# A change to a kernel

A Trainium2 kernel in Tile. Each change is traced through the code before it is run; then its result is given, and at the end why.

## The inputs

From the reference program:

~~~python
D_MODEL = 1024
BATCH = 1
SEQ = 512
DEPTH = 1
RET_HEADS = D_MODEL // 256
RET_QK_DIM = D_MODEL
RET_V_DIM = 2 * D_MODEL
RET_HEAD_QK = RET_QK_DIM // RET_HEADS
RET_HEAD_V = RET_V_DIM // RET_HEADS
RET_CHUNK = 128
ROPE_BASE = 10000.0
GN_EPS = 1e-5
CONV_DIM = D_MODEL
CONV_WIDTH = 31
LN_EPS = 1e-5
RMS_EPS = 1e-6
IN_SPLITS = (RET_QK_DIM, RET_QK_DIM, RET_V_DIM, RET_V_DIM, CONV_DIM, CONV_DIM, CONV_DIM, D_MODEL, D_MODEL)
IN_WIDTH = sum(IN_SPLITS)
MEM_LEN = 256
EPS = 1e-6
HEAD_DIM = 64
ATTN_WIDTH = D_MODEL // 2
ATTN_Q_HEADS = ATTN_WIDTH // HEAD_DIM
ATTN_KV_HEADS = 2
ATTN_REP = ATTN_Q_HEADS // ATTN_KV_HEADS
KV_WIDTH = ATTN_KV_HEADS * HEAD_DIM
WINDOW = 128
ATTN_BLOCK = 128
SGU_WIDTH = D_MODEL - ATTN_WIDTH
SGU_GROUP_DIM = 64
SGU_GROUPS = SGU_WIDTH // SGU_GROUP_DIM
SGU_CHUNK = 128
IN_WIDTH_2 = ATTN_WIDTH + 2 * KV_WIDTH + 2 * SGU_WIDTH
X_HEADS = 4
X_HEAD_DIM = D_MODEL // X_HEADS
N_GROUPS = 4
EXPERTS_PER_GROUP = 8
TOP_K = 2
MOE_BLOCK = 256
def setup_inputs(seed=0):
    out = dict(first_inputs(seed))
    for name, value in second_inputs(seed + 1).items():
        if name != "x":
            out[name + "_2"] = value
    return out
def setup_inputs(seed=0):
    import zlib
    import numpy as np
    out = dict(_drawn_inputs(seed))
    spreads = {}
    factors = {'conv_b': 4.25,
     'conv_ln_g': 4.19,
     'conv_ln_b': 8.0,
     'post_norm_g': 3.744,
     'q_norm_2': 2.953,
     'attn_sinks_2': 4.419,
     'sgu_norm_2': 4.14,
     'out_norm_sgu_2': 2.86,
     'norm_cross_2': 6.414,
     'norm_mem_2': 5.247,
     'cq_norm_2': 5.503,
     'ck_norm_2': 5.935,
     'norm_ffn_2': 8.0}
    for name, (base, spread) in spreads.items():
        noise = np.random.default_rng([zlib.crc32(name.encode()), seed]).standard_normal(out[name].shape)
        drawn = base * np.exp(spread * noise) if base else spread * noise
        out[name] = __import__('jax').numpy.asarray(drawn.astype(out[name].dtype))
    for name, factor in factors.items():
        out[name] = (out[name] * factor).astype(out[name].dtype)
    return out
~~~

## The kernel

This version passes the check below. Parts that the changes do not touch are left out, as marked.

~~~python
import math
from collections import deque
from contextlib import ExitStack
import numpy as np
import concourse.bass as bass
import concourse.tile as tile
from concourse import mybir
F32 = mybir.dt.float32
F32R = mybir.dt.float32r
I32 = mybir.dt.int32
BF16 = mybir.dt.bfloat16
U32 = mybir.dt.uint32
AF = mybir.ActivationFunctionType
OP = mybir.AluOpType
AX = mybir.AxisListType
PSUM = bass.MemoryType.PSUM
DRAM = bass.MemoryType.DRAM
T, D = 512, 1024
KT = D // 128
NT = T // 128
TWO_PI = 2.0 * math.pi
PI_C1 = 6.28125
PI_C2 = round((TWO_PI - PI_C1) * 2.0 ** 19) / 2.0 ** 19
PI_C3 = TWO_PI - PI_C1 - PI_C2
PI_F = 3.1415925
C_TRI, C_SGU, C_BAND, C_IOTA, C_FREQ, C_M0, C_M1, C_RR, C_E32, C_PIX, C_G32, C_PAD = (
    0, 128, 256, 512, 576, 577, 578, 580, 644, 676, 678, 710)
C_N = 750
CAP = 64
# ... lines 30 to 53 left out
V_SPEC = [("pre_norm_g", 8), ("conv_b", 8), ("conv_ln_g", 8), ("conv_ln_b", 8), ("norm_mem_2", 8),
          ("b_ada", 24), ("ck_norm_2", 2), ("c", 8), ("post_norm_g", 8), ("norm_ffn_2", 8)]
V_OFF = {}
# ... lines 57 to 60 left out
V_N = _o
R_SPEC = ["q_norm_2", "k_norm_2", "attn_sinks_2", "sgu_norm_2", "cq_norm_2"]
# ... lines 63 to 78 left out
class Ring:
    def __init__(self):
        self.slots, self.i = [], 0
    def add(self, *tiles):
        self.slots.append(tiles)
    def next(self):
        self.i += 1
        t = [p.tile(shape, dtype, name=name) for p, name, shape, dtype in self.slots[(self.i - 1) % len(self.slots)]]
        return t if len(t) > 1 else t[0]
def build(tc, I, out):
    nc = tc.nc
    V, A, G, PE = nc.vector, nc.scalar, nc.gpsimd, nc.tensor
    es = ExitStack()
    def pool(name, **kw):
        return tc.tile_pool(name=name, bufs=kw.pop("bufs", 1), reuse_waits="tile", **kw)
# ... lines 94 to 96 left out
    dp = es.enter_context(tc.tile_pool(name="scratch", bufs=1, space=DRAM))
    sp = es.enter_context(pool("small", bufs=4))
    wp = es.enter_context(pool("wring"))
    def ps():
        return pp.tile([128, 512], F32, name="ps")
    psx = [ps]
    raws, wsp = Ring(), Ring()
    RAW, HALF = [128, 4, 512], [128, 1024]
    for j in range(3):
        raws.add((wp, f"raw{j}", RAW, F32))
    def wsp_add(*pn):
        wsp.add(*[(p, n, HALF, F32R) for p, n in pn])
    for j in range(4):
        wsp_add((wp, f"wh{j}"), (wp, f"wl{j}"))
    def mm(o, l, r, start, stop):
        PE.matmul(o, l, r, start=start, stop=stop)
    def mm3(o, ah, al, bh, bl, start, stop):
        mm(o, al, bh, start, False)
        mm(o, ah, bl, False, False)
        mm(o, ah, bh, False, stop)
    def split(hi, lo, src, E=V):
        A.copy(hi, src)
        E.tensor_sub(lo, src, hi.bitcast(F32))
    bgq = deque()
    def bg(n):
        for _ in range(n):
            if bgq:
                bgq.popleft()()
    def wload(parts, k0, nk=4):
        r = raws.next()
        c = 0
        for ap in parts:
            n = ap.shape[1]
            nc.sync.dma_start(r[:, :nk, c:c + n],
                              ap[k0 * 128:(k0 + nk) * 128, :].rearrange("(k p) n -> p k n", p=128))
            c += n
        return r, c
    def wsplit(src, n=512, E=V):
        w = [t.rearrange("p (k n) -> p k n", k=2)[:, :, :n] for t in wsp.next()]
        split(w[0], w[1], src, E)
        return w
    lo_engine = [V]
    def chunks(parts, kt):
        for k0 in range(0, kt, 4):
            r, n = wload(parts, k0)
            for s in range(2):
                yield k0 + 2 * s, *wsplit(r[:, 2 * s:2 * s + 2, :n], n, lo_engine[0]), n
# ... lines 144 to 156 left out
    def proj_a(parts, xh, xl, kt, nbg=0, tiles=NT):
        b = [ps() for _ in range(tiles)]
        for k0, wh, wl, n in chunks(parts, kt):
            for m in range(tiles):
                c = slice(m * 128, m * 128 + 128)
                for j in range(2):
                    k = k0 + j
                    mm3(b[m][:, :n], xh[:, k, c], xl[:, k, c], wh[:, j, :n], wl[:, j, :n], k == 0, k == kt - 1)
            bg(nbg)
        return b
    cst = cp.tile([128, C_N], F32, name="cst")
    ident = cp.tile([128, 128], F32, name="ident")
    nc.scalar.dma_start(ident, I["ident"])
    mhalf = cp.tile([128, 32], F32, name="mhalf")
    V.memset(mhalf, -0.5)
    onesf = cp.tile([128, 128], F32, name="onesf")
    V.memset(onesf, 1.0)
    def rstd(o, ss, n, eps):
        V.tensor_scalar(o, ss, 1.0 / n, eps, OP.mult, OP.add)
        w = o.shape[1]
        G.tensor_tensor(o, o, mhalf[:, :w], op=OP.pow)
    def transpose(o, i):
        PE.transpose(o, i, ident[:i.shape[0], :i.shape[0]])
    p1 = ExitStack()
    hp = p1.enter_context(pool("h"))
    hH = hp.tile([128, KT, T], F32R, name="hH")
    hL = hp.tile([128, KT, T], F32R, name="hL")
    cosT = hp.tile([128, T], F32, name="cosT")
    sinT = hp.tile([128, T], F32, name="sinT")
    kscr = dp.tile([128, 2048], F32, name="kscr")
    vscr = dp.tile([128, 2048], F32, name="vscr")
    xscr = dp.tile([T, D], F32, name="xscr")
    slots = [dp.tile([CAP * 32, 2], F32, name=f"slots{m}") for m in range(NT)]
    p0 = ExitStack()
    zp = p0.enter_context(pool("p0", side="right"))
    memt = zp.tile([128, 2, D], F32, name="memt")
    for m in range(2):
        nc.sync.dma_start(memt[:, m, :], I["mem_2"][0, m * 128:(m + 1) * 128, :])
    vec = cp.tile([128, V_N], F32, name="vec")
    nc.scalar.dma_start(vec, I["vec"])
    def vcol(n, j):
        o = V_OFF[n] + j
        return vec[:, o:o + 1]
    junk = zp.tile([128, D], F32, name="junk")
    mH = zp.tile([128, KT, 256], F32R, name="mH")
    mL = zp.tile([128, KT, 256], F32R, name="mL")
    def mem_transposes(k2):
        b = ps()
        for j in range(2):
            for m in range(2):
                transpose(b[:, j * 256 + m * 128:j * 256 + m * 128 + 128],
                          memt[:, m, (2 * k2 + j) * 128:(2 * k2 + j + 1) * 128])
        return b
    def mem_features(k2, b):
        for j in range(2):
            k = 2 * k2 + j
            s = slice(j * 256, j * 256 + 256)
            A.activation(mH[:, k, :], b[:, s], AF.Copy, scale=vcol("norm_mem_2", k))
            V.scalar_tensor_tensor(mL[:, k, :], b[:, s], vcol("norm_mem_2", k), mH[:, k, :].bitcast(F32),
                                   op0=OP.mult, op1=OP.subtract)
    ssm = sp.tile([128, 2], F32, name="ssm")
    rsm = sp.tile([128, 2], F32, name="rsm")
    rsm2 = sp.tile([128, 2], F32, name="rsm2")
    def mem_scales():
        for m in range(2):
            A.activation(junk, memt[:, m, :], AF.Square, accum_out=ssm[:, m:m + 1])
        rstd(rsm, ssm, D, 1e-6)
        V.tensor_mul(rsm2, rsm, rsm)
    xt = zp.tile([128, NT, D], F32, name="xt")
    def x_load(m):
        nc.sync.dma_start(xt[:, m, :], I["x"][0, m * 128:(m + 1) * 128, :])
    ssx = sp.tile([128, 4], F32, name="ssx")
    rsx = sp.tile([128, 4], F32, name="rsx")
    adar = {}
    def ada_load(j, q):
        r = zp.tile([128, 4, 512], F32, name="adar", bufs=3)
        for i in range(2):
            c = i * D + j * 256
            nc.sync.dma_start(r[:, :, i * 256:i * 256 + 256],
                              I["w_ada"][0, q * 512:q * 512 + 512, c:c + 256].rearrange("(k p) n -> p k n", p=128))
        adar[j, q] = r
    ada_loads = deque((j, q) for j in range(4) for q in range(2))
    def ada_next(n):
        for _ in range(n):
            if ada_loads:
                ada_load(*ada_loads.popleft())
    def features(j):
        macc = zp.tile([128, 512], F32, name="macc", bufs=2)
# ... lines 245 to 257 left out
        modc = sp.tile([128, 4], F32, name="modc")
# ... lines 259 to 261 left out
        msc = sp.tile([128, 2], F32, name="msc")
        V.scalar_tensor_tensor(msc, modc[:, 2:], 1.0, vec[:, pg:pg + 2], op0=OP.add, op1=OP.mult)
        for i in range(2):
# ... lines 265 to 268 left out
            h32 = zp.tile([128, T], F32, name="h32", bufs=2)
# ... lines 270 to 279 left out
        def load(k0):
            if nraw[0] == 0:
                r = raws.next()
                for s in (0, 2):
                    nc.sync.dma_start(r[:, s:s + 2], w[s * 128:s * 128 + 256, :].rearrange("(k p) n -> p k n", p=128))
            else:
                r, n = wload([w], k0)
            nraw[0] += 1
            if nraw[0] > 1 and early:
                early.popleft()()
            return r
# ... lines 291 to 303 left out
    def key_norm(bk):
        ss = sp.tile([128, 4], F32, name="ssk")
# ... lines 306 to 309 left out
        rs = sp.tile([128, 4], F32, name="rsk")
# ... lines 311 to 315 left out
        for m in range(2):
            kn = zp.tile([128, 2, 256], F32, name="kn", bufs=2)
# ... lines 318 to 321 left out
    def key_store(nb, kns):
        kS = zp.tile([128, 2, 2, 256], F32, name="kS")
        for m in range(2):
            b = ps()
            for h in range(2):
                for dt in range(2):
                    transpose(b[:, (dt * 2 + h) * 128:(dt * 2 + h) * 128 + 128], kns[m][:, h, dt * 128:dt * 128 + 128])
            for dt in range(2):
                A.activation(kS[:, :, dt, m * 128:m * 128 + 128],
                             b[:, dt * 256:dt * 256 + 256].rearrange("p (h t) -> p h t", h=2),
                             AF.Copy, scale=vcol("ck_norm_2", dt))
        G.dma_start(kscr[:, nb * 1024:nb * 1024 + 1024], kS.rearrange("p a b c -> p (a b c)"))
    def value_store(nb, bv):
        for m in range(2):
            vS = zp.tile([128, 512], F32, name="vS", bufs=2)
            A.activation(vS, bv[m], AF.Copy, scale=rsm[:, m:m + 1])
            G.dma_start(vscr[:, m * D + nb * 512:m * D + nb * 512 + 512], vS)
    ck, cv_ = I["w_ck_2"], I["w_cv_2"]
    EN = mybir.EngineType
# ... lines 341 to 358 left out
    W = I["w_in"][0]
# ... lines 360 to 363 left out
    pos = zp.tile([128, T], I32, name="pos")
    nc.sync.dma_start(pos, I["positions"].to_broadcast([128, T]))
    ang = zp.tile([128, T], F32, name="ang")
    V.tensor_copy(ang, pos)
    V.tensor_scalar(ang, ang, cst[:, C_FREQ:C_FREQ + 1], None, OP.mult)
    nn = zp.tile([128, T], F32, name="nn")
# ... lines 370 to 378 left out
    cw = hp.tile([128, KT, 31], F32, name="cw")
# ... lines 380 to 383 left out
    ya = yp.tile([128, KT, T], F32, name="ya")
    p3 = ExitStack()
    rp = p3.enter_context(pool("ret", side="right"))
    ascr = dp.tile([128, KT, T], F32, name="ascr")
    csum = yp.tile([128, T], F32, name="csum")
    def conv_half(hf):
        bu = proj_b([W[:, 7168 + hf * 512:7168 + hf * 512 + 512]], hH, hL, KT) if hf else conv_gate
        sg = rp.tile([128, NT, 512], F32, name="zs")
# ... lines 392 to 394 left out
        for m in range(4):
            k = hf * 4 + m
            ap = rp.tile([128, 30 + T], F32, name=f"apad{m}")
# ... lines 398 to 400 left out
            def tap(j, k=k, ap=ap, st=st):
                if j == 0:
                    st["o"] = rp.tile([128, T], F32, name="cvo", bufs=2)
                    V.tensor_scalar(st["o"], ap[:, 0:T], cw[:, k, 0:1], vcol("conv_b", k), OP.mult, OP.add)
                else:
                    V.scalar_tensor_tensor(st["o"], ap[:, j:j + T], cw[:, k, j:j + 1], st["o"], op0=OP.mult, op1=OP.add)
                if j == 30:
                    if k == 0:
                        V.tensor_copy(csum, st["o"])
                    else:
                        V.tensor_add(csum, csum, st["o"])
                    G.dma_start(ascr[:, k, :], st["o"])
            for j in range(31):
                bgq.append(lambda j=j, tap=tap: tap(j))
    def transposes(h, y):
        yH = rp.tile([128, 4, T], F32R, name="yH")
        yL = rp.tile([128, 4, T], F32R, name="yL")
        for it in range(NT):
            b = ps()
            for f in range(4):
                transpose(b[:, f * 128:f * 128 + 128], y[it][:, f * 128:f * 128 + 128])
            s = slice(it * 128, it * 128 + 128)
            bb = b.rearrange("p (f t) -> p f t", f=4)
            A.copy(yH[:, :, s], bb)
            V.tensor_sub(yL[:, :, s], bb, yH[:, :, s].bitcast(F32))
        return yH, yL
    def ret_out(h, yH, yL, nbg):
        for nb in range(2):
            b = proj_b([I["w_ret_out"][0, h * 512:(h + 1) * 512, nb * 512:nb * 512 + 512]], yH, yL, 4, nbg)
            for m in range(4):
                k = nb * 4 + m
                if h == 0:
                    A.copy(ya[:, k, :], b[m])
                else:
                    V.tensor_add(ya[:, k, :], b[m], ya[:, k, :])
    NBG = 4
    conv_half(0)
    prev = None
    for h in range(4):
        dec = rp.tile([128, T], F32, name="dec", bufs=1)
# ... lines 441 to 445 left out
        for a in range(2):
            rH = rp.tile([128, 2, T], F32R, name=f"rH{a}")
            rL = rp.tile([128, 2, T], F32R, name=f"rL{a}")
            for s in range(2):
                t1 = rp.tile([128, T], F32, name="t1", bufs=2)
                t2 = rp.tile([128, T], F32, name="t2", bufs=2)
# ... lines 452 to 465 left out
        vH = rp.tile([128, NT, 512], F32R, name="vH")
        vL = rp.tile([128, NT, 512], F32R, name="vL")
        for m in range(NT):
            split(vH[:, m, :], vL[:, m, :], b[m])
        SH, SL = [], []
        for jt in range(NT):
# ... lines 472 to 476 left out
            s32 = rp.tile([128, T], F32, name="t1", bufs=2)
            V.tensor_mul(s32[:, :n], b[:, :n], dec[:, :n])
            sH = rp.tile([128, n], F32R, name=f"sH{jt}")
            sL = rp.tile([128, n], F32R, name=f"sL{jt}")
# ... lines 481 to 486 left out
        zs = rp.tile([128, NT, 512], F32, name="zs")
# ... lines 488 to 490 left out
        for it in range(NT):
# ... lines 492 to 495 left out
            st = sp.tile([128, 6], F32, name="bnst")
            V.bn_stats(st, b)
            mv = sp.tile([128, 2], F32, name="bnmv")
            V.bn_aggr(mv, st)
            rs = sp.tile([128, 1], F32, name="bnrs")
            rstd(rs, mv[:, 1:2], 1, 1e-5)
            o = rp.tile([128, 512], F32, name="t2", bufs=2)
# ... lines 503 to 505 left out
    def col(c0, nb):
        return [W[:, c0 + nb * 512:c0 + nb * 512 + 512]]
    def gate_a(nb, tiles):
        b = proj_b(col(9216, nb), hH, hL, KT, NBG)
        for m in range(4):
            A.activation(tiles[m], b[m], AF.Sigmoid)
    def quads(*names):
        r = []
        for n in names:
            t = rp.tile([128, 4 // len(names), T], F32, name=n)
            r += [t[:, j, :] for j in range(4 // len(names))]
        return r
# ... lines 518 to 530 left out
    for k in range(KT):
        t = xp.tile([128, T], F32, name=f"cv{k}")
        nc.sync.dma_start(t, ascr[:, k, :])
        cv.append(t)
    sgb = xp.tile([128, KT, T], F32, name="sgb")
    def gate_b(nb):
        b = proj_b(col(10240, nb), hH, hL, KT, 1)
        for m in range(4):
            A.activation(sgb[:, nb * 4 + m, :], b[m], AF.Sigmoid)
    gacc = xp.tile([128, D], F32, name="gacc")
    def ada_gate(k2):
        r = xp.tile([128, 2, D], F32, name="adg")
        G.dma_start(r, I["w_ada"][0, k2 * 256:k2 * 256 + 256, 2048:].rearrange("(k p) n -> p k n", p=128))
        for j in range(2):
            if k2 == 0 and j == 0:
                V.tensor_scalar(gacc, r[:, j], vcol("c", 0), None, OP.mult)
            else:
                V.scalar_tensor_tensor(gacc, r[:, j], vcol("c", 2 * k2 + j), gacc, op0=OP.mult, op1=OP.add)
    for k2 in range(4):
        bgq.append(lambda k2=k2: ada_gate(k2))
    gcol = cp.tile([128, 8], F32, name="gcol")
    def gate_col():
        b = ps()
        for j in range(8):
            mm(b[:, j:j + 1], gacc[:, j * 128:j * 128 + 128], onesf[:, :1], True, True)
        V.tensor_add(gcol, b[:, :8], vec[:, V_OFF["b_ada"] + 16:V_OFF["b_ada"] + 24])
        V.tensor_mul(gcol, gcol, vec[:, V_OFF["post_norm_g"]:V_OFF["post_norm_g"] + 8])
# ... lines 558 to 560 left out
    mu = xp.tile([128, T], F32, name="mu")
    V.tensor_scalar(mu, mups, 1.0 / D, None, OP.mult)
    sqs = xp.tile([128, T], F32, name="sqs")
    for k in range(KT):
# ... lines 565 to 567 left out
        else:
            sq = xp.tile([128, T], F32, name="sq", bufs=2)
# ... lines 570 to 574 left out
    rsl = sp.tile([128, 4], F32, name="rsl")
# ... lines 576 to 583 left out
    cH = xp.tile([128, KT, T], F32R, name="cH")
    cL = xp.tile([128, KT, T], F32R, name="cL")
    for nb in range(2):
        b = proj_b(col(8192, nb), hH, hL, KT)
        for m in range(4):
            k = nb * 4 + m
            zt = xp.tile([128, T], F32, name="sq", bufs=2)
# ... lines 591 to 595 left out
    gH = hp.tile([128, KT, T], F32R, name="hH")
    gL = hp.tile([128, KT, T], F32R, name="hL")
# ... lines 598 to 611 left out
    jk = lp.tile([128, 512], F32, name="jk")
    xi_ = [0]
    def xslot(shape, dtype=F32R):
        xi_[0] += 1
        return lp.tile(shape, dtype, name=f"X{(xi_[0] - 1) % 5}")
    two = {"gain": 0, "xs": 0}
    def alt(n, shape=(128, D)):
        two[n] += 1
        return lp.tile(list(shape), F32, name=f"{n}{two[n] % 2}")
    def gain(ap):
        g = alt("gain")
        G.dma_start(g, ap.to_broadcast([128, D]))
        return g
    def block(parts, kt=KT):
        return list(chunks(parts, kt))
    def tile_mm(ws, xh, xl, o):
        n = ws[0][3]
        kt = 2 * len(ws)
        for k0, wh, wl, _ in ws:
            for j in range(2):
                k = k0 + j
                mm3(o[:, :n], xh(k), xl(k), wh[:, j, :n], wl[:, j, :n], k == 0, k == kt - 1)
    def xtile(xs):
        xT = xslot([128, 2, KT, 128])
        for hf in range(2):
            b = psx[0]()
            for j in range(4):
                k = hf * 4 + j
                transpose(b[:, j * 128:j * 128 + 128], xs[:, k * 128:k * 128 + 128])
            bb = b.rearrange("p (k t) -> p k t", k=4)
            A.copy(xT[:, 0, hf * 4:hf * 4 + 4, :], bb)
            V.tensor_sub(xT[:, 1, hf * 4:hf * 4 + 4, :], bb, xT[:, 0, hf * 4:hf * 4 + 4, :].bitcast(F32))
        return xT
    def norm_tile(x, g):
        xs = alt("xs")
        ss = sp.tile([128, 1], F32, name="ss1")
        A.activation(xs, x, AF.Square, accum_out=ss)
        rs = sp.tile([128, 1], F32, name="rs1")
        rstd(rs, ss, D, 1e-6)
        V.scalar_tensor_tensor(xs, x, rs, g, op0=OP.mult, op1=OP.mult)
        return xs
# ... lines 653 to 658 left out
    xr = [lp.tile([128, D], F32, name=f"xr{m}") for m in range(NT)]
    ssy = sp.tile([128, NT, 2], F32, name="ssy", bufs=1)
    g_mix = gain(I["norm_mix_2"].unsqueeze(0))
    xn, xT = [], []
    for nb in range(2):
        ws = block([I["w_out"][0, :, nb * 512:nb * 512 + 512]])
        s = slice(nb * 512, nb * 512 + 512)
        for m in range(NT):
# ... lines 667 to 672 left out
            if nb == 1:
                xi = lp.tile([128, D], F32, name=f"X{4 - m % 3}")
                G.dma_start(xi, I["x"][0, m * 128:(m + 1) * 128, :])
                s1 = sp.tile([128, 1], F32, name="ss1")
                V.tensor_add(s1, ssy[:, m, 0:1], ssy[:, m, 1:2])
                rs = sp.tile([128, 1], F32, name="rs1")
# ... lines 679 to 688 left out
    def pmm():
        return pq.tile([128, 512], F32, name="pmm", bufs=3)
    def psc():
        return pq.tile([128, 512], F32, name="psc", bufs=2)
    def ptr():
        return pq.tile([128, 512], F32, name="ptr", bufs=2)
    def ppv():
        return pq.tile([128, 512], F32, name="ppv", bufs=1)
    psx[0] = ptr
    rows = ap_.tile([128, 904], F32, name="rows")
    G.dma_start(rows, I["rows"].to_broadcast([128, 904]))
    qg, kg, sink, sgn = rows[:, :64], rows[:, 64:128], rows[:, 128:136], rows[:, 136:648]
    sgb = ap_.tile([128, 8], F32, name="sgb")
    G.dma_start(sgb, I["sgbt"])
    sgw = ap_.tile([128, 8, 128], F32, name="sgw")
# ... lines 704 to 707 left out
    def bc(ap, n):
        return ap.unsqueeze(2).to_broadcast([128, ap.shape[1], n])
    W2 = I["w_in_2"]
    kT = ap_.tile([128, 2, 2, NT, 128], F32R, name="kT")
    vS = ap_.tile([128, NT, 128], F32, name="vS")
# ... lines 713 to 719 left out
    ws = block([W2[:, :512]])
    def xk(m):
        return (lambda k: xT[m][:, 0, k, :]), (lambda k: xT[m][:, 1, k, :])
    def head_norm(b, nh, g, o, perm):
        A.activation(jk[:, :nh * 64], b, AF.Square)
        ss = sp.tile([128, 8], F32, name="ss8")[:, :nh]
        V.tensor_reduce(ss, jk[:, :nh * 64].rearrange("p (h d) -> p h d", h=nh), AX.X, OP.add)
        rs = sp.tile([128, 8], F32, name="rs8")[:, :nh]
        rstd(rs, ss, 64, 1e-6)
        V.tensor_mul(o, b.rearrange("p (h d) -> p h d", h=nh), bc(rs, 64))
        V.tensor_mul(o, o, g[:, None, :].to_broadcast([128, nh, 64]))
    qb = []
    def kv_tile(m):
        b = psc() if m < 2 else pmm()
        for k in range(KT):
            w = wkv[k // 4]
            mm3(b[:, :256], xT[m][:, 0, k, :], xT[m][:, 1, k, :], w[0][:, k % 4], w[1][:, k % 4], k == 0, k == KT - 1)
        kn = ap_.tile([128, 2, 64], F32, name="kn", bufs=3)
        head_norm(b[:, :128], 2, kg, kn, False)
        A.copy(vS[:, m, :], b[:, 128:256])
        return kn
    def kv_keys(m, kn):
        bt = ptr()
        transpose(bt[:, :128], kn.rearrange("p h d -> p (h d)"))
        for s in range(2):
            mk = cst[:, C_M0 + s:C_M0 + s + 1]
            A.activation(kT[:, 0, s, m, :], bt[:, :128], AF.Copy, scale=mk)
            V.scalar_tensor_tensor(kT[:, 1, s, m, :], bt[:, :128], mk, kT[:, 0, s, m, :].bitcast(F32),
                                   op0=OP.mult, op1=OP.subtract)
    at = []
    sinkp = sink.rearrange("p (s j) -> p j s", s=2)
    def q_mm(m):
        b = pmm()
        tile_mm(ws, *xk(m), b)
        return b
    def attend(m, b):
        qn = ap_.tile([128, 2, 4, 64], F32, name="qn")
        head_norm(b, 8, qg, qn.rearrange("p s j d -> p (s j) d"), True)
        qj = ap_.tile([128, 4, 2, 64], F32, name="qj")
# ... lines 759 to 762 left out
        qT = ap_.tile([128, 2, 4, 128], F32R, name="qT")
# ... lines 764 to 770 left out
        P = ap_.tile([128, 4, 2, 256], F32, name="P")
        mx = sp.tile([128, 4, 2], F32, name="mx")
# ... lines 773 to 779 left out
        nm = sp.tile([128, 4, 2], F32, name="nm")
        V.tensor_tensor(nm, mx, sinkp, OP.max)
        es_ = sp.tile([128, 4, 2], F32, name="es")
# ... lines 783 to 785 left out
        sm = sp.tile([128, 4, 2], F32, name="sm")
        bo = ppv()
        for j in range(4):
# ... lines 789 to 794 left out
            PT = ap_.tile([128, 512], F32, name="PT", bufs=1)
# ... lines 796 to 806 left out
        t = ap_.tile([128, 8, 64], F32, name=f"at{m}")
        smh = sp.tile([128, 2, 4], F32, name="smh")
# ... lines 809 to 812 left out
    def products(m):
        kns.append(kv_tile(m))
        qs.append(q_mm(m))
# ... lines 816 to 824 left out
    ws = block([W2[:, 768:1280]])
    us = []
    for m in range(NT):
        b = pmm()
        tile_mm(ws, *xk(m), b)
        u = ap_.tile([128, 512], F32, name=f"u{m}")
        A.activation(u, b, AF.Gelu_apprx_tanh)
        us.append(u)
    ws = block([W2[:, 1280:1792]])
    g_out = alt("gain")
    G.dma_start(g_out, I["onorm"].to_broadcast([128, D]))
    mT = []
    for m in range(NT):
        b = pmm()
        tile_mm(ws, *xk(m), b)
        vg = ap_.tile([128, 512], F32, name="qn")
        A.activation(vg, b, AF.Gelu_apprx_tanh)
        ss = sp.tile([128, 1], F32, name="ss1")
        A.activation(jk, vg, AF.Square, accum_out=ss)
        rs = sp.tile([128, 1], F32, name="rs1")
# ... lines 845 to 847 left out
        for g in range(8):
            mm(bo[:, g * 64:g * 64 + 64], sgw[:, g, :], vg[:, g * 64:g * 64 + 64], True, True)
        sg = ap_.tile([128, 8, 64], F32, name="qj")
        V.tensor_add(sg, bo.rearrange("p (g d) -> p g d", g=8), bc(sgb, 64))
        sg = sg.rearrange("p g d -> p (g d)")
        V.tensor_mul(sg, sg, us[m])
        ss = sp.tile([128, 2], F32, name="ss2")
        A.activation(jk, at[m], AF.Square, accum_out=ss[:, 0:1])
        A.activation(jk, sg, AF.Square, accum_out=ss[:, 1:2])
        rs = sp.tile([128, 2], F32, name="rs2")
# ... lines 858 to 861 left out
        mT.append(xtile(xs))
    def out_proj(w, xTs, nb, before=None, after=None):
        s = slice(nb * 512, nb * 512 + 512)
        ws = block([w[:, s]])
        for m in range(NT):
            b = pmm()
            tile_mm(ws, lambda k: xTs(m, 0, k), lambda k: xTs(m, 1, k), b)
            if before:
                before(m)
            V.tensor_add(xr[m][:, s], b, xr[m][:, s])
            if after:
                after(m)
    xn, xT = [], []
    g_crs = gain(I["norm_cross_2"].unsqueeze(0))
    mTs = lambda m, l, k: mT[m][:, l, k, :]
    out_proj(I["w_out_2"], mTs, 0)
    out_proj(I["w_out_2"], mTs, 1, lambda m: xT.append(xtile(xn[m - 2])) if m > 1 else None,
             lambda m: xn.append(norm_tile(xr[m], g_crs)))
    p5.close()
    p5 = ExitStack()
    ap_ = p5.enter_context(pool("crs"))
    p6 = ExitStack()
    op_ = p6.enter_context(pool("ot", side="right"))
    kT = ap_.tile([128, 4, 2, 256], F32, name="kT")
    nc.sync.dma_start(kT.rearrange("p h d m -> p (h d m)"), kscr)
    vS = ap_.tile([128, 2, D], F32, name="vS")
    nc.sync.dma_start(vS.rearrange("p a b -> p (a b)"), vscr)
    cqg = ap_.tile([128, 256], F32, name="cqg")
    G.dma_start(cqg, I["rows"][:, 648:].to_broadcast([128, 256]))
    oT = []
    for nb in range(2):
        ws = block([I["w_cq_2"][:, nb * 512:nb * 512 + 512]])
        for m in range(NT):
            b = pmm()
            tile_mm(ws, *xk(m), b)
            if nb == 0 and m < 2:
                xT.append(xtile(xn[m + 2]))
            ss = sp.tile([128, 2], F32, name="ss2")
            for h in range(2):
                A.activation(jk[:, :256], b[:, h * 256:h * 256 + 256], AF.Square, accum_out=ss[:, h:h + 1])
            rs = sp.tile([128, 2], F32, name="rs2")
            rstd(rs, ss, 256, 1e-6)
            qn = ap_.tile([128, 512], F32, name="qn", bufs=2)
# ... lines 905 to 910 left out
            qT = ap_.tile([128, 4, 128], F32, name="qT", bufs=2)
            A.copy(qT.rearrange("p j t -> p (j t)"), bt)
            bs = psc()
            for h in range(2):
                for dt in range(2):
                    mm(bs[:, h * 256:h * 256 + 256], qT[:, 2 * h + dt, :], kT[:, 2 * nb + h, dt, :], dt == 0, dt == 1)
            nm = sp.tile([128, 2], F32, name="nm2")
            V.tensor_reduce(nm, bs.rearrange("p (h t) -> p h t", h=2), AX.X, OP.max)
            V.tensor_scalar(nm, nm, -0.0625, None, OP.mult)
            P = ap_.tile([128, 2, 256], F32, name="P", bufs=2)
            sm = sp.tile([128, 2], F32, name="sm2")
# ... lines 922 to 931 left out
            PT = ap_.tile([128, 512], F32, name="PT", bufs=2)
            V.tensor_copy(PT, bt)
            bo = ppv()
            for h in range(2):
                for dt in range(2):
                    c = slice((2 * h + dt) * 128, (2 * h + dt) * 128 + 128)
                    f0 = (2 * nb + h) * 256 + dt * 128
                    for q in range(2):
                        mm(bo[:, c], vS[:, q, f0:f0 + 128], PT[:, (h * 2 + q) * 128:(h * 2 + q) * 128 + 128],
                           q == 0, q == 1)
            bb = bo.rearrange("p (k t) -> p k t", k=4)
            if nb == 0:
                o = op_.tile([128, 2, 4, 128], F32R, name=f"oT{m}")
# ... lines 945 to 948 left out
            V.tensor_sub(o[:, 1], bb, o[:, 0].bitcast(F32))
    p5.close()
    mp = es.enter_context(pool("moe"))
    pre = es.enter_context(pool("pre"))
    trib = mp.tile([128, 256], BF16, name="trib")
    V.tensor_copy(trib[:, :128], cst[:, C_TRI:C_TRI + 128])
# ... lines 955 to 961 left out
    def mt_(name, *shape, dtype=F32):
        return mp.tile([128, *shape], dtype, name=name)
    def bcm(ap, n):
        return ap[:, None, :].to_broadcast([128, NT, n])
# ... lines 966 to 980 left out
    for m in range(NT):
        nc.sync.dma_start(slots[m].rearrange("(p s) v -> p (s v)", p=64), zero[:64, :CAP])
    rt = [{} for m in range(NT)]
    rb = []
    NE = 4
    iota64 = cst[:, None, C_IOTA:C_IOTA + 64].to_broadcast([128, NE, 64])
    def one_hot(o, m, places, E=V):
        ne = places.shape[1]
        E.tensor_tensor(o[:, m, :ne], iota64[:, :ne], bc(places, 64), OP.is_equal)
    def r_norm(m):
        x = xr[m]
        nc.scalar.dma_start(out[m * 128:m * 128 + 128, :], x)
        xs = alt("xs")
        ss = sp.tile([128, 1], F32, name="ss1")
        A.activation(xs, x, AF.Square, accum_out=ss)
        rt[m].update(xs=xs, ss=ss)
    def r_transpose(m):
        x = xr[m]
        h32 = mp.tile([128, KT, 128], F32, name="OH", bufs=2)
        for hf in range(2):
            b = ptr()
            for j in range(4):
                k = hf * 4 + j
                transpose(b[:, j * 128:j * 128 + 128], x[:, k * 128:k * 128 + 128])
            bb = b.rearrange("p (k t) -> p k t", k=4)
            A.copy(h32[:, hf * 4:hf * 4 + 4, :], bb)
        rt[m].update(h32=h32)
    def r_rstd(m):
        rt[m]["rs"] = sp.tile([128, 1], F32, name="rs1")
        rstd(rt[m]["rs"], rt[m]["ss"], D, 1e-6)
    def by_feature(ap):
        return ap.rearrange("t (c p k) -> t c k p", c=2, k=4)
    def tiles(ap):
        return ap.rearrange("t (c k p) -> t c k p", c=2, k=4)
    def r_scale(m):
        A.activation(tiles(rt[m]["xs"]), by_feature(xr[m]), AF.Copy, scale=rt[m]["rs"])
    def r_gain(m):
        V.tensor_mul(rt[m]["xs"], rt[m]["xs"], g_ffn)
        nc.scalar.dma_start(xscr[m * 128:m * 128 + 128, :], rt[m]["xs"])
    def r_high(m):
        h = xslot([128, 2, D])
        A.copy(h[:, 0], rt[m]["xs"])
        hm.append(h)
    def r_low(m):
        V.tensor_sub(hm[m][:, 1], rt[m]["xs"], hm[m][:, 0].bitcast(F32))
    def r_logits(m):
        b = rb[0][:, m * 40:m * 40 + 40]
        for k in range(KT):
            mm(b, rt[m]["h32"][:, k, :], wr[:, k, :], k == 0, k == KT - 1)
        rt[m].update(b=b)
    def r_choice(m):
# ... lines 1032 to 1043 left out
        if m == 0:
            V.tensor_copy(pre_[:, m], Mb[:, m])
        elif m < NT - 1:
            V.tensor_add(pre_[:, m], pre_[:, m - 1], Mb[:, m])
    def r_place(m):
        b = rb[0][:, 160 + m * 32:192 + m * 32]
        if m:
            mm(b, trib[:, 128:], pre_[:, m - 1], True, False)
        mm(b, trib[:, :128], Mb[:, m], m == 0, True)
        rt[m].update(p=b)
    def r_place2(m):
        V.scalar_tensor_tensor(pm1[:, m], rt[m]["p"], 1.0, Mb[:, m], op0=OP.add, op1=OP.mult)
    def oTs(m, l, k):
        return oT[(k // 4) * 4 + m][:, l, k % 4, :]
    out_proj(I["w_co_2"], oTs, 0)
    ws = block([I["w_co_2"][:, 512:]])
    k = raws.i % 3
    for n in ("pre0", "pre1"):
        raws.add((pre, n, RAW, F32))
    raws.slots, raws.i = [raws.slots[j] for j in (3, 4, k, (k + 1) % 3, (k + 2) % 3)], 0
    k = wsp.i % 6
    wsp.slots, wsp.i = wsp.slots[k:] + wsp.slots[:k], 0
    wsp_add((lp, "xs1"), (lp, "gain1"))
    pieces = []
    for e in range(33):
        w1 = [("w1", e, c) for c in range(4)] if e < 32 else []
        w3 = [("w3", e, c) for c in range(4)] if e < 32 else []
        w2 = [("w2", e - 1, c) for c in range(4)] if e else []
        pieces += w1 + (w3 + w2 if e == 31 else w3[:2] + w2[:2] + w3[2:] + w2[2:])
    split_of, raw_of = {}, {}
    def piece_load(i):
        n, e, c = pieces[i]
        r = raws.next()
        w = I[n + "_2"][e]
        if n == "w2":
            r = r.rearrange("p (k a) b -> p k (a b)", k=2)
            if i >= len(pieces) - 8:
                for j in range(2):
                    nc.sync.dma_start(r[:, j, :], w[c * 128 + j:c * 128 + 256:2, :])
            else:
                nc.sync.dma_start(r, w[c * 128:c * 128 + 256, :].rearrange("(p k) n -> p k n", p=128))
            for j in range(2):
                raw_of[i + j] = r[:, j, :].rearrange("p (k n) -> p k n", k=2)
        else:
            nc.sync.dma_start(r, w[c * 256:c * 256 + 512, :].rearrange("(p k) n -> p k n", p=128))
            for j in range(2):
                raw_of[i + j] = r[:, 2 * j:2 * j + 2, :]
    def piece_hi(i):
        split_of[i] = [t.rearrange("p (k n) -> p k n", k=2) for t in wsp.next()]
        A.copy(split_of[i][0], raw_of[i])
    def piece_lo(i, E):
        E.tensor_sub(split_of[i][1], raw_of[i], split_of[i][0].bitcast(F32))
    for i in (0, 2, 4):
        piece_load(i)
    p8 = ExitStack()
    p8.enter_context(tc.manual_schedule(engines={EN.PE, EN.DVE, EN.Activation, EN.Pool}))
    meta = mt_("meta", NT, 34)
    banks = {"pa": pmm, "pg": psc, "py": ptr, "ph": ppv}
    def pget(n):
        return banks[n]()
    class Gather:
        def __init__(self, places, metas, gcol, ne, xget, OH=None):
            self.places, self.metas, self.gcol, self.ne, self.OH, self.k = places, metas, gcol, ne, OH, 0
            self.begun = deque()
            self.xg = [xget() for e in range(ne)]
        def start(self):
            if self.OH is None:
                self.OH = mp.tile([128, NT, NE, 64], F32R, name="OH", bufs=2)
                for m in range(NT):
                    one_hot(self.OH, m, self.places[:, m])
        def sums(self, b, k, tiles):
            w = self.ne * 64
            for l in range(2):
                for m in tiles:
                    mm(b[:, l * w:l * w + w], self.rows(k, l, m), self.OH[:, m, :self.ne], m == 0, m == NT - 1)
        def begin(self, k, bank):
            for l in range(2):
                for m in range(NT - 2):
                    if l == m == 0:
                        mm(bank, self.rows(k, l, m), self.OH[:, 0:NT + 1:NT].rearrange("p a e s -> p a (e s)"), True, False)
                    else:
                        self.more(bank, k, l, m)
            self.begun.append(bank)
        def rows(self, k, l, m):
            return hm[m][:, l, k * 128:k * 128 + 128]
        def more(self, bank, k, l, m, stop=False):
            mm(bank[:, l * 256:l * 256 + 256], self.rows(k, l, m), self.OH[:, m], False, stop)
        def step(self, n=1):
            ne, OH = self.ne, self.OH
# ... lines 1133 to 1149 left out
        def finish(self):
            ne, OH = self.ne, self.OH
            b = pget("pg")
            for e in range(ne):
                for m in range(NT):
                    mm(b[:64, e * 64:e * 64 + 34], OH[:, m, e, :].bitcast(F32), self.metas[:, m], m == 0, m == NT - 1)
            bb = b[:64, :ne * 64].rearrange("p (e c) -> p e c", e=ne)
            mg = mp.tile([128, NE], F32, name="mg", bufs=2)
            for l in range(2):
                V.tensor_copy(mg[l * 64:l * 64 + 64, :ne], b[:64, self.gcol:self.gcol + (ne - 1) * 65 + 1:65])
            trash = cst[:64, C_PIX + 1:C_PIX + 2]
            ix = mp.tile([64, NE], F32, name="ix", bufs=2)
            V.tensor_scalar(ix[:, :ne], bb[:, :, 1], trash, None, OP.mult)
            V.tensor_scalar(ix[:, :ne], ix[:, :ne], trash, -1.0, OP.subtract, OP.mult)
            V.tensor_add(ix[:, :ne], ix[:, :ne], bb[:, :, 0])
            ii = mp.tile([64, NE], I32, name="ii", bufs=2)
            V.tensor_copy(ii[:, :ne], ix[:, :ne])
            self.mg, self.ii = mg, ii
# ... lines 1168 to 1170 left out
    def group(g, OH=None):
        return Gather(pm1[:, :, g * NE:g * NE + NE], meta, 2 + g * NE, NE, xgs.next, OH)
    def co(m, b, part):
        for k0, wh, wl, _ in ws[2 * part:2 * part + 2]:
            for j in range(2):
                k = k0 + j
                mm3(b, oTs(m, 0, k), oTs(m, 1, k), wh[:, j], wl[:, j], k == 0, k == KT - 1)
    def r_add(m, b):
        V.tensor_add(xr[m][:, 512:], b, xr[m][:, 512:])
# ... lines 1180 to 1224 left out
    OH0 = mp.tile([128, NT + 1, NE, 64], F32R, name="OH", bufs=2)
# ... lines 1226 to 1234 left out
    for n in ("pg", "pa"):
        g0.begin(len(g0.begun), pget(n))
    r_choice(2)
    r_logits(3)
    for n in ("pg", "pa", "py", "py"):
        g0.begin(len(g0.begun), pget(n))
    r_place(2)
    r_place2(2)
# ... lines 1243 to 1258 left out
    piece_lo(5, V)
    p6.close()
    ex = mt_("ex", NT, 4)
    ge = mt_("ge", NT)
# ... lines 1263 to 1284 left out
    def places():
        w32 = late_[:, 384:].rearrange("p (m e) -> p m e", m=NT)
        V.tensor_sub(el, Mb, o2)
        for c, o in enumerate((el, o2)):
            V.tensor_mul(w32, o, pm1)
            V.tensor_reduce(pqv[:, :, c], w32, AX.X, OP.add)
        V.tensor_scalar(pen, pqv, float(CAP), float(1 << 20), OP.is_gt, OP.mult)
        V.tensor_scalar(pqv, pqv, 32.0, -32.0, OP.mult, OP.add)
        V.tensor_add(pqv, pqv, gi[:, :, :2])
        V.tensor_add(pqv, pqv, pen)
        V.tensor_copy(pi, pqv)
    def table():
        for c, o in enumerate((gs, ge)):
            V.tensor_scalar(dat[:, :, c, 0], meta[:, :, 0], 1.0, None, OP.add)
            V.tensor_copy(dat[:, :, c, 1], o)
        for c in range(2):
            for m in range(NT):
                G.indirect_dma_start(out=slots[m], out_offset=bass.IndirectOffsetOnAxis(ap=pi[:, m, c:c + 1], axis=0),
                                     in_=dat[:, m, c, :], in_offset=None, bounds_check=CAP * 32 - 1, oob_is_err=False)
    def table_back():
        for m in range(NT):
            G.dma_start(rows[:64, 1, m * CAP:m * CAP + CAP], slots[m].rearrange("(s e) v -> s (e v)", e=32))
    def table_sum():
        t = rows[:64, 1, 512:512 + CAP]
        V.tensor_reduce(t, rows[:64, 1, :NT * CAP].rearrange("p (m v) -> p v m", m=NT), AX.X, OP.add)
        t = t.rearrange("p (e v) -> p e v", v=2)
        for l in range(2):
            V.tensor_copy(tg[l * 64:l * 64 + 64], t[:, :, 1])
        u = rows[:64, 1, 640:672]
        V.tensor_scalar(u, t[:, :, 0], 0.0, float(1 << 20), OP.is_equal, OP.mult)
        V.scalar_tensor_tensor(u, t[:, :, 0], 1.0, u, op0=OP.subtract, op1=OP.add)
        V.tensor_copy(ti[:64], u)
    def up(b, x, k0, w):
        for j in range(2):
            k = k0 + j
            mm(b, x[:, k, :], w[1][:, j, :], k == 0, False)
            mm(b, x[:, k, :], w[0][:, j, :], False, k == KT - 1)
    def up_whole(b, x, k0, w):
        for j in range(2):
            k = k0 + j
            mm(b, x[:, k, :].bitcast(F32), w[:, j, :], k == 0, k == KT - 1)
    def whole(i):
        n, e, c = pieces[i]
        return n == "w1" and (c == 2 or e == 0 and c == 3)
    def down(yb, hd, f, w):
        for q in range(2):
            mm(yb[q], hd[:, f], w[1][:, q, :], f == 0, False)
            mm(yb[q], hd[:, f], w[0][:, q, :], False, f == 3)
    def add_parts(b, aS, q):
        for f in range(4):
            c = (q * 4 + f) * 64
            mm(b[:, c:c + 64], aS[:, q, f // 2 * 256 + f % 2:f // 2 * 256 + 256:2], cst[:, C_RR:C_RR + 64], True, True)
    def hidden(b):
        t = mp.tile([128, 256], F32, name="hs", bufs=2)
        A.activation(t, b[:, :256], AF.Silu)
        V.tensor_mul(t, t, b[:, 256:])
        hd = mp.tile([128, 4, 128], F32R, name="hd", bufs=2)
        t = t.rearrange("p (f s) -> p f s", f=4)
        split(hd[:, :, :64], hd[:, :, 64:], t)
        return hd
    def combine(yb, gate, idx, y=None):
        if y is None:
            y = lp.tile([128, D], F32, name="xs0")
        for q in range(2):
            c = slice(q * 512, q * 512 + 512)
            A.activation(y[:64, c], yb[q][:64], AF.Copy, scale=gate[:64])
            V.scalar_tensor_tensor(y[:64, c], yb[q][64:], gate[64:], y[:64, c], op0=OP.mult, op1=OP.add)
        G.indirect_dma_start(out=out, out_offset=bass.IndirectOffsetOnAxis(ap=idx[:, :1], axis=0),
                             in_=y[:64, :], in_offset=None, bounds_check=T - 1, oob_is_err=False,
                             compute_op=OP.add)
    p6 = ExitStack()
    pre2 = p6.enter_context(pool("pre2", side="right"))
    for n in ("q0", "q1"):
        raws.add((pre2, n, RAW, F32))
    raws.add((lp, "X0", RAW, F32))
    g0.step(4)
    st = [{} for e in range(32)]
    late = {}
    def after(i, d, f):
        late.setdefault(i + d, []).append(f)
    def prepare(i):
        if i % 2 == 0:
            if raws.i == 8 and len(raws.slots) == 8:
                for j in (1, 2, 3):
                    raws.add((lp, f"X{j}", RAW, F32))
            if raws.i == 11 and len(raws.slots) == 11:
                p6.close()
                raws.slots, raws.i = raws.slots[:5] + raws.slots[7:], 0
                xp2 = p6.enter_context(pool("xg2", side="right"))
                k = wsp.i % len(wsp.slots)
                wsp.slots, wsp.i = wsp.slots[k:] + wsp.slots[:k], 0
                wsp_add((xp2, "wh7"), (xp2, "wl7"))
                wsp.slots = wsp.slots[-1:] + wsp.slots[:-1]
            piece_load(i)
        if not whole(i):
            piece_hi(i)
            piece_lo(i, V)
    def s_copy1(e):
        st[e]["aS"] = lp.tile([128, 2, 512], F32, name="gain0")
        A.copy(st[e]["aS"][:, 0], st[e]["w1"])
    def s_add1(e):
        st[e]["b"] = pget("ph")
        add_parts(st[e]["b"], st[e]["aS"], 0)
    def s_copy3(e):
        A.copy(st[e]["aS"][:, 1], st[e]["w3"])
    def s_add3(e):
        add_parts(st[e]["b"], st[e]["aS"], 1)
    def s_hidden(e):
        st[e]["hd"] = hidden(st[e]["b"])
    def s_combine(e):
        y = xgs.next().rearrange("p k t -> p (k t)").bitcast(F32) if e == 31 else None
        if e < NE:
            gate, ids = g0.mg[:, e:e + 1], g0.ii[:, e:e + 1]
        else:
            gate, ids = tg[:, e:e + 1], ti[:64, e:e + 1]
        combine(st[e]["y"], gate, ids, y)
    def fetch(o, ids):
        G.indirect_dma_start(out=o, out_offset=None, in_=xscr, in_offset=bass.IndirectOffsetOnAxis(ap=ids, axis=0),
                             bounds_check=T - 1, oob_is_err=False)
    def turn(x):
        b = pget("pg")
        for k in range(KT):
            transpose(b[:, k * 64:k * 64 + 64], x[:, k * 128:k * 128 + 128])
        return b.rearrange("p (k s) -> p k s", k=KT)
    def parts(b, xg):
        A.copy(xg[:, :, :64], b)
        V.tensor_sub(xg[:, :, 64:], b, xg[:, :, :64].bitcast(F32))
    def s_fetch(e):
        fetch(rows[:64, e % 2], ti[:64, e:e + 1])
    def s_turn(e):
        st[e]["xb"] = turn(rows[:64, e % 2])
    def s_parts(e):
        st[e]["xg"] = xgs.next()
        parts(st[e]["xb"], st[e]["xg"])
    late_ = lp.tile([128, 512], F32, name="jk")
    cnt, exb = late_[:32, :128], late_[:32, 128:256]
    npre = mp.tile([128, 33], F32, name="npre")
    nblk = mp.tile([128, 1], I32, name="nblk")
    def blocks():
        b = pget("pg")
        for m in range(NT):
            mm(b[:32, :128], Mb[:, m], trib[:, 128:], m == 0, m == NT - 1)
        V.tensor_copy(cnt, b[:32, :128])
        V.tensor_scalar(exb, cnt, float(CAP), None, OP.is_gt)
        for j in range(2, T // CAP):
            V.scalar_tensor_tensor(exb, cnt, float(j * CAP), exb, op0=OP.is_gt, op1=OP.add)
    def blocks_before():
        b = pget("pg")
        mm(b[:, :33], exb, cst[:32, C_TRI:C_TRI + 33], True, True)
        V.tensor_copy(npre, b[:, :33])
        V.tensor_copy(nblk, npre[:, 32:33])
    done = 6
    for i, (n, e, c) in enumerate(pieces):
        look = 5 if i < 8 else 4 if i < len(pieces) - 10 else 3
        while done < len(pieces) and done < i + look:
            prepare(done)
            done += 1
        g = g0
        s_ = st[e]
        if e < NE:
            s_["xg"] = g.xg[e]
        if i in (1, 2):
            g.step(2)
# ... lines 1448 to 1450 left out
        if i == 4:
            rows = lp.tile([128, 2, D], F32, name="X4")
            G.memset(rows[:64], 0.0)
            table()
        if i == 11:
            g.finish()
            table_back()
        if i == 18:
            table_sum()
        if n != "w2":
            if c == 0:
                s_[n] = pget("pa")
            if whole(i):
                up_whole(s_[n], s_["xg"], 2 * c, raw_of[i])
            else:
                up(s_[n], s_["xg"], 2 * c, split_of.pop(i))
        else:
            if c == 0:
                s_["y"] = [pget("pg" if e == 31 else "py") for _ in range(2)]
            down(s_["y"], s_["hd"], c, split_of.pop(i))
        raw_of.pop(i)
        if c == 3:
            if n == "w1":
                after(i, 1, lambda e=e: s_copy1(e))
                after(i, 2, lambda e=e: s_add1(e))
            elif n == "w3":
                d = (1, 2, 3) if e < 31 else (0, 1, 3)
                after(i, d[0], lambda e=e: s_copy3(e))
                after(i, d[1], lambda e=e: s_add3(e))
                after(i, d[2], lambda e=e: s_hidden(e))
            else:
                after(i, 1 if e < 31 else 0, lambda e=e: s_combine(e))
        if n == "w3" and e == 1 and c == 3:
            after(i, 1, blocks)
            after(i, 5, blocks_before)
        if n == "w1" and e < 32:
            if c == 1 and NE <= e + 1 < 32:
                after(i, 0, lambda e=e: s_turn(e + 1))
                after(i, 1, lambda e=e: s_parts(e + 1))
            if c == 3 and NE <= e + 2 < 32:
                after(i, 0, lambda e=e: s_fetch(e + 2))
        for f in late.pop(i, ()):
            f()
    p8.close()
    jt = mp.tile([128, 1], F32, name="jt")
    V.memset(jt, 0.0)
    blk = mp.tile([128, 4], F32, name="cur")
    curi = mp.tile([128, 1], I32, name="curi")
    sel = mp.tile([128, 32], F32, name="sel")
    sl2 = mp.tile([128, 32], F32, name="sl2")
    pl = mp.tile([128, NT, 1], F32, name="pl")
    mt2 = mp.tile([128, NT, 34], F32, name="mt2")
# ... lines 1503 to 1505 left out
    with tc.For_i(0, nv, 1):
# ... lines 1507 to 1527 left out
        parts(turn(rows[:64, 0]), ga.xg[0])
        w1, w3, w2 = (I[n][bass.ds(ev, 1)].rearrange("o k n -> (o k) n") for n in ("w1_2", "w3_2", "w2_2"))
        aS = lp.tile([128, 2, 512], F32, name="gain0")
        b = pget("ph")
        for q, w in enumerate((w1, w3)):
            a = pget("pa")
            for k0 in (0, 4):
                r = raws.next()
                nc.sync.dma_start(r, w[k0 * 128:k0 * 128 + 512, :].rearrange("(p k) n -> p k n", p=128))
                for j in (0, 2):
                    up(a, ga.xg[0], k0 + j, wsplit(r[:, j:j + 2, :]))
            A.copy(aS[:, q], a)
            add_parts(b, aS, q)
        hd = hidden(b)
        yb = [pget("py") for _ in range(2)]
        for f in (0, 2):
            r = raws.next().rearrange("p (k a) b -> p k (a b)", k=2)
            nc.sync.dma_start(r, w2[f * 128:f * 128 + 256, :].rearrange("(p k) n -> p k n", p=128))
            for j in range(2):
                down(yb, hd, f + j, wsplit(r[:, j, :].rearrange("p (k n) -> p k n", k=2)))
        combine(yb, ga.mg[:, 0:1], ga.ii[:, 0:1])
    p6.close(); pps2.close(); p4.close(); es.close()
_INS = ["x", "positions", "w_ada", "w_in", "w_ret_out", "w_conv_out", "w_out", "mem_2", "norm_mix_2", "w_in_2",
        "w_out_2", "norm_cross_2", "w_cq_2", "w_ck_2", "w_cv_2", "w_co_2", "w1_2", "w3_2", "w2_2"]
def kernel(**inputs):
    import concourse.bacc as _bacc
    from concourse.bass_utils import run_bass_kernel_spmd as _run
    nc = _bacc.Bacc("TRN2", target_bir_lowering=False, num_devices=1)
    data = {name: np.ascontiguousarray(inputs[name]) for name in _INS}
    data.update(layouts(inputs))
    data["cst"], data["dec"] = const_tables()
    arrays, args = {}, {}
    for name, a in data.items():
        arrays[f"in_{name}_dram"] = a
        args[name] = nc.dram_tensor(f"in_{name}_dram", a.shape, mybir.dt.from_np(a.dtype), kind="ExternalInput").ap()
    out = nc.dram_tensor("out_0_dram", (T + CAP, D), F32, kind="ExternalOutput").ap()
# ... lines 1564 to 1568 left out
~~~

## The check

Each version is built for the chip and then run in the instruction-level simulator with its race detector on. The run must end, and the outputs must be finite and agree with the reference within bounds. A version can fail by a data race, a semaphore race, a deadlock, NaN or inf, wrong values, a read of memory that it has not written, or a refusal by the build. The simulator fills memory that was never written with NaN and refuses most reads of bytes that still belong to an earlier tile. Tile gives a tile its slot at its first write; tiles of one tag take their slots in the order in which the code first writes them, while other ready work may be reordered; a deadlock over slots is found when the kernel is built.

## Change 1, to the kernel above

~~~diff
--- before.py
+++ after.py
@@ -1325,11 +1325,15 @@
             mm(b, x[:, k, :].bitcast(F32), w[:, j, :], k == 0, k == KT - 1)
     def whole(i):
         n, e, c = pieces[i]
-        return n == "w1" and (c == 2 or e == 0 and c == 3)
+        return n == "w1" and (c == 2 or e == 0 and c == 3) or n == "w2" and e == 31 and c > 1
     def down(yb, hd, f, w):
         for q in range(2):
             mm(yb[q], hd[:, f], w[1][:, q, :], f == 0, False)
             mm(yb[q], hd[:, f], w[0][:, q, :], False, f == 3)
+    def down_whole(yb, hd, fs, ws):
+        for q in range(2):
+            for f, w in zip(fs, ws):
+                mm(yb[q], hd[:, f].bitcast(F32), w[:, q, :], False, f == 3)
     def add_parts(b, aS, q):
         for f in range(4):
             c = (q * 4 + f) * 64
@@ -1367,14 +1371,6 @@
             if raws.i == 8 and len(raws.slots) == 8:
                 for j in (1, 2, 3):
                     raws.add((lp, f"X{j}", RAW, F32))
-            if raws.i == 11 and len(raws.slots) == 11:
-                p6.close()
-                raws.slots, raws.i = raws.slots[:5] + raws.slots[7:], 0
-                xp2 = p6.enter_context(pool("xg2", side="right"))
-                k = wsp.i % len(wsp.slots)
-                wsp.slots, wsp.i = wsp.slots[k:] + wsp.slots[:k], 0
-                wsp_add((xp2, "wh7"), (xp2, "wl7"))
-                wsp.slots = wsp.slots[-1:] + wsp.slots[:-1]
             piece_load(i)
         if not whole(i):
             piece_hi(i)
@@ -1455,7 +1451,7 @@
         if i == 11:
             g.finish()
             table_back()
-        if i == 18:
+        if i == 24:
             table_sum()
         if n != "w2":
             if c == 0:
@@ -1467,8 +1463,12 @@
         else:
             if c == 0:
                 s_["y"] = [pget("pg" if e == 31 else "py") for _ in range(2)]
-            down(s_["y"], s_["hd"], c, split_of.pop(i))
-        raw_of.pop(i)
+            if not whole(i):
+                down(s_["y"], s_["hd"], c, split_of.pop(i))
+            elif c == 3:
+                down_whole(s_["y"], s_["hd"], (2, 3), (raw_of[i - 1], raw_of[i]))
+        if not (n == "w2" and e == 31 and c == 2):
+            raw_of.pop(i)
         if c == 3:
             if n == "w1":
                 after(i, 1, lambda e=e: s_copy1(e))
@@ -1488,7 +1488,7 @@
                 after(i, 0, lambda e=e: s_turn(e + 1))
                 after(i, 1, lambda e=e: s_parts(e + 1))
             if c == 3 and NE <= e + 2 < 32:
-                after(i, 0, lambda e=e: s_fetch(e + 2))
+                after(i, 1 if e == 2 else 0, lambda e=e: s_fetch(e + 2))
         for f in late.pop(i, ()):
             f()
     p8.close()
~~~

### Trace

1. The hunks in order.
 - `whole`: pieces with `n == "w2" and e == 31 and c > 1` now count as whole.
 - `down_whole`: new fp32 matmuls from `hd[:, f].bitcast(F32)` and raw weights into `yb[q]`.
 - `prepare`: the block at `raws.i == 11` goes (close of `pre2`, ring reset, pool `xg2`, `wh7`/`wl7`).
 - `table_sum()` moves from i = 18 to i = 24; it touches `rows[:64, 1]`, `tg`, `ti`.
 - Main loop: w2 whole pieces skip `down`; c == 3 issues `down_whole` with `raw_of[i - 1]`; `raw_of.pop` is skipped once.
 - `s_fetch(e + 2)` is delayed by one piece when e == 2.

2. Piece numbering. For e = 0, w2 is empty, so pieces are w1 0-3 and w3 4-7. For e = 1: w1 8-11, w3 12,13, w2(0) 14,15, w3 16,17, w2(0) 18,19. For e = 2: w1 20-23, w3 24,25, w2(1) 26,27, w3 28,29, w2(1) 30,31. e = 3 begins at 32. e = 31 begins at 8 + 30·12 = 368: w1 368-371, w3 372-375, w2(30) 376-379. The last round gives w2(31) 380-383. The tuple holds `e - 1` = 31, so the new clause of `whole` is true exactly at 382 and 383.

3. Who loads and splits 382 and 383? `prepare(382)` is even, so `piece_load(382)` runs with c = 2. Since 382 >= 376 the two strided DMAs fill `r[:, 0]` and `r[:, 1]` from rows `256 + j` to 512 by 2. `raw_of[382]` and `raw_of[383]` become [128, 2, 512] views of one tile. Neither is split, so `split_of` has no entry, and the new branch `if not whole(i)` never pops one. At 382 nothing is issued and the entry is kept. At 383 `(raw_of[i - 1], raw_of[i])` finds both, then `raw_of.pop(383)` succeeds. No KeyError arises.

4. Do the operands match by index? `hd` is [128, 4, 128], so `hd[:, f]` is [128, 128]; `w[:, q, :]` is [128, 512] in F32. The output `yb[q]` is [128, 512] fp32, one 2 KiB bank. This is the shape class of `up_whole`, where `x[:, k, :].bitcast(F32)` meets a 512-column raw slice. Both operands are F32 in SBUF and the output is in PSUM. Feature order: `add_parts` takes hidden features with step 2 within each 256, so f = 2 is even rows and f = 3 odd rows of 256..511; raw j = 0 and 1 hold exactly those. `zip` pairs 2 with `raw_of[382]` and 3 with `raw_of[383]`.

5. Accumulation flags. At 380 `down` with f = 0 issues `start=True` on both banks, once each, then adds. At 381, f = 1, only adds. At 383 for q = 0: f = 2 with start False, f = 3 with stop True; likewise q = 1. The Trainium skill's PSUM page says a matmul without `first_mm` adds where the bit is set; the f = 0 and f = 1 writes covered all 128 partitions and 512 columns, so bits are set. Could something clear them between 381 and 383? Only another start in the same two `pg` banks could. The y tiles are live until `combine`, and `s_turn` needs `e + 1 < 32`, so no later `pg` tile comes inside this loop.

6. Value of the sum. The halves of `hd` are high in columns 0-63 and low in 64-127. The old form multiplied each by high and low weights; the new one multiplies each by the full fp32 weight. Output partitions 0-63 and 64-127 stay hi·w and lo·w, and `combine` adds them with `gate[64:]`. Precision does not fall.

7. Is `hd` of expert 31 ready? w3 c = 3 is at 375 with d = (0, 1, 3), so `s_hidden` runs at 378, before 380. `s_combine(31)` is filed with delay 0 at 383 and popped at the end of that same trip, after `down_whole` has been issued.

8. Raw ring. After `raws.i = 0`, loads 0, 2, 4 use slots 0-2, i = 3. Adding q0, q1, X0 gives eight slots. Loads 6, 8 use slots 3, 4; 10, 12 use q0, q1; 14 uses X0, i = 8. At `prepare(16)` X1-X3 are added, eleven slots; 16, 18, 20 use slots 8-10. `prepare(22)` has i = 11, and 11 % 11 = 0 gives slot 0, the same physical slot as the old reset. The eight-slot condition cannot fire again. Load 382 is number 191, slot 191 % 11 = 4. With lookahead at most 5 pieces only about three loads are unread, so reuse of a slot always waits for readers earlier in the code.

9. Waits that left with the block: the close of `pre2` and its release before `wh7` was written in its place. Nothing now reuses those bytes inside the loop, so no wait is missing. Is `xp2` read elsewhere? It was local to `prepare`. The final `p6.close()` now closes the pool `pre2` once.

10. Split ring. It stays at seven pairs, the seventh being `xs1`/`gain1`. Before piece 22 there are 22 - 3 = 19 splits (2, 3 and 10 are whole), next index 19 % 7 = 5. At most five pieces are split ahead, under seven, so the slot wanted next was last read by a `down` or `up` issued earlier. Under the manual order the engines form no cycle: e.g. the A copy for piece i + 4 waits on PE reads of a piece at or before i - 3.

11. Space. `pre2` holds 2 × 8 KiB and now lasts; the old tail held 8 KiB in `xg2`. Does a later tile need the freed bytes? `mp` and `lp` are opened before `pre2`, yet take tiles later (`npre`, `jt`, `mt2`), so their extent must already be counted while `pre2` is open, and `pre2` coexisted with them in the earlier version. The total cannot be formed, since some allocations are in omitted lines.

12. `table_sum` at 24. `table_back()` at 11 writes `rows[:64, 1, :256]`. Between 18 and 24, does anything overwrite it? `blocks` (18) and `blocks_before` (22) use `late_`, `exb`, `npre` and `pg` banks. `s_fetch(4)` writes `rows[:64, 0]`, a different half. `s_fetch(5)` writes half 1 at i = 35, after the sum.

13. First reads of `ti` and `tg`. `s_fetch(4)` is filed at i = 23 (e = 2, c = 3) with delay 1, so it runs in `late.pop(24)`, at the end of trip 24; `table_sum()` is called near that trip's start. Without the new delay it would have read `ti` before its write. `s_turn(4)` is at 33, `s_parts(4)` at 34, the use at e = 4 from 44. `tg` is first read by `s_combine(4)`, far later. G has the fetch waiting on V, and V waits on the slot table DMA issued at 11; neither waits back.

14. The `For_i` body. 192 loads leave 192 % 11 = 5, so its six `raws.next()` calls take q0, q1, X0-X3, all in pools still open; `rows` sits in X4 and is apart. Its twelve `wsplit` calls wrap over seven pairs, each read by the matmuls following it. Lines 1503-1505 and 1507-1527 are omitted and no fault rests on them.

15. Weighing. No step leads to a fault. The riskiest new access is `s_fetch(4)` reading `ti` just after the moved `table_sum`; `after(i, 1 if e == 2 else 0, ...)` closes it. The second is `raw_of[i - 1]` at 383, closed by the skipped pop. The remaining doubt is the longer life of `pre2` against unseen allocations. The forecast is that the version passes.

Verdict before the run: it passes the check (chance of passing: 87 in 100).

### Result

The version passed the check. It also gave the right result on a Trainium2 chip.

## Why change 1 passed

A near version read memory that it had not written, or went out of bounds:

~~~text
RuntimeError: Attempt to read data for sbuf tensor ti_8607 (id: 1056) accessed memory that's potentially conflicting with
  - vS_7364 (line 887, 
~~~

From that version to this one:

~~~diff
--- before.py
+++ after.py
@@ -1452,5 +1452,5 @@
             g.finish()
             table_back()
-        if i == 26:
+        if i == 24:
             table_sum()
         if n != "w2":
@@ -1489,5 +1489,5 @@
                 after(i, 1, lambda e=e: s_parts(e + 1))
             if c == 3 and NE <= e + 2 < 32:
-                after(i, 0, lambda e=e: s_fetch(e + 2))
+                after(i, 1 if e == 2 else 0, lambda e=e: s_fetch(e + 2))
         for f in late.pop(i, ()):
             f()
~~~

The place most easily broken is the moved producer of `ti`. `table_sum()` ends in `V.tensor_copy(ti[:64], u)`, and the first reader is `s_fetch(4)`, which uses `ti[:64, e:e + 1]` as DMA offsets. Piece 23 is w1, e = 2, c = 3, so with delay 0 the fetch is issued at the end of trip 23, before a sum at i = 24. `after(i, 1 if e == 2 else 0, ...)` files it under 24. In that trip `table_sum()` comes before `late.pop(i, ())`, so the write precedes the read in code order and Tile can order the pair. The next fetch is issued at 35.

The near version called `table_sum()` at i = 26 and kept delay 0. Its `s_fetch(4)` at 23 therefore preceded any write of `ti`, and the message names a read of `ti_8607` in bytes that may still belong to `vS_7364`. The message does not name the reading instruction; `s_fetch(4)` is the likely one, as the first reader in code order.

The rule, from the check's description and the message, is that a tile needs its first write before its first read. The tail also holds: pieces 382 and 383 are never split, and `raw_of[382]` is kept for `down_whole`.

The trace in hindsight. Step 13 decided it: it placed the fetch in `late.pop(24)` after `table_sum()` and said that without the delay `ti` would be read before its write, which the near version's message bears out. Step 9 is false in "Nothing now reuses those bytes inside the loop": `q0` and `q1` now stay in the 11-slot ring, so load indices 16 and 17 (pieces 32 and 34) write them again. Those are tracked tile reuses, so its finding stands. The other counts hold: 368, 380-383, 191 % 11 = 4, 19 % 7 = 5, 192 % 11 = 5. Step 11 could not form the space total and inferred fit; the successful build settles it. Steps 10 and 14 rest partly on left-out lines, for the ring length and the loop body.

To carry over. When the call that first writes a tile is moved to a later trip of an unrolled schedule, compute the trip of its earliest reader, including deferred calls, and check the order of the two calls within a shared trip.
